# A change to a kernel

A Trainium2 kernel in raw Bass. Each change is traced through the code before it is run; then its result is given, and at the end why.

## The inputs

From the reference program:

~~~python
D_MODEL = 1024
BATCH = 1
SEQ = 512
DEPTH = 1
D_CONV = 1024
CONV_K = 31
D_RNN = 1280
LRU_HEADS = 16
LRU_BLOCK = D_RNN // LRU_HEADS
LRU_CONV_K = 4
LRU_C = 8.0
D_FF = ((int(math.ceil(8 * D_MODEL / 3)) + 255) // 256) * 256
IN_SPLITS = (2 * D_CONV, D_RNN, D_RNN, D_MODEL, D_MODEL)
D_IN = sum(IN_SPLITS)
EPS = 1e-6
D_FF_2 = 2816
N_MOD = 9
GLA_HEADS = 4
GLA_DK = D_MODEL // 2
GLA_DV = D_MODEL
GLA_HK = GLA_DK // GLA_HEADS
GLA_HV = GLA_DV // GLA_HEADS
GLA_RANK = 16
GLA_TAU = 16.0
GLA_CHUNK = 64
FOX_HEADS = 16
FOX_HD = D_MODEL // FOX_HEADS
FOX_W = FOX_HEADS * FOX_HD
Q_BLOCK = 128
SPLITS = (GLA_DK, GLA_DK, GLA_DV, GLA_RANK, GLA_DV, FOX_W, FOX_W, FOX_W, FOX_HEADS, D_MODEL, D_MODEL)
IN_COLS = 2 * GLA_DK + 2 * GLA_DV + GLA_RANK + 3 * FOX_W + FOX_HEADS + 2 * D_MODEL
_drawn_inputs = setup_inputs
def setup_inputs(seed=0):
    out = dict(first_inputs(seed))
    for name, value in second_inputs(seed + 1).items():
        if name != "x":
            out[name + "_2"] = value
    return out
def setup_inputs(seed=0):
    import zlib
    import numpy as np
    out = dict(_drawn_inputs(seed))
    spreads = {}
    factors = {'norm1_g': 4.742,
     'b_in': 2.683,
     'conv_dw_b': 10.443,
     'conv_ln_g': 28.54,
     'conv_ln_b': 29.64,
     'conv_b_out': 20.989,
     'lru_conv_b': 3.307,
     'lru_ba': 29.467,
     'lru_bx': 25.29,
     'norm2_g': 11.569,
     'norm_f_g': 2.668,
     'g_post_2': 3.064,
     'b_a_2': 4.912,
     'b_f_2': 52.408,
     'g_gla_2': 64.879,
     'w_pb_2': 4.3}
    for name, (base, spread) in spreads.items():
        noise = np.random.default_rng([zlib.crc32(name.encode()), seed]).standard_normal(out[name].shape)
        drawn = base * np.exp(spread * noise) if base else spread * noise
        out[name] = __import__('jax').numpy.asarray(drawn.astype(out[name].dtype))
    for name, factor in factors.items():
        out[name] = (out[name] * factor).astype(out[name].dtype)
    return out
~~~

## The kernel

This version passes the check below. Parts that the changes do not touch are left out, as marked.

~~~python
from contextlib import ExitStack
import concourse.bass as bass
from concourse import mybir
F32 = mybir.dt.float32
F32R = mybir.dt.float32r
I32 = mybir.dt.int32
U8 = mybir.dt.uint8
ACT = mybir.ActivationFunctionType
ALU = mybir.AluOpType
AX_X = mybir.AxisListType.X
ds = bass.ds
P = 128
T = 512
D = 1024
KD = D // P
# ... lines 16 to 20 left out
FA, FB = 12, 10
# ... lines 22 to 24 left out
FOX_HEADS, FOX_HD = 16, 64
# ... lines 26 to 33 left out
def make_plan():
    ffn = lambda n: [(f"gu{n}a", 4 * FA, 2 * FA), (f"dn{n}a", k_panels(FA, KD), KD),
# ... lines 36 to 65 left out
FILL_A = {n: 8 * i for i, n in enumerate(["h1", "u2", "hf1", "hf2", "hmix2", "ob", "hf3"])}
FILL_B = {}
# ... lines 68 to 70 left out
    FILL_B[_n] = _b
    _b += _c
NORM = {n: i for i, n in enumerate(["n1", "ln", "n2", "nf", "post1", "post2", "post3"])}
# ... lines 74 to 84 left out
def build(nc, stream, ada, xT, cols_d, consts_d, masks_d, wa2_d, out, spill_ga, spill_gb, spill_rv):
    ctx = ExitStack()
    with ctx:
        def sb(name, shape, dt=F32):
            return ctx.enter_context(nc.sbuf_tensor(name, shape, dt))
        def sem(name):
            return ctx.enter_context(nc.semaphore(name))
# ... lines 92 to 94 left out
        a_hi = sb("a_hi", [P, KD, T], F32R)
        a_lo = sb("a_lo", [P, KD, T], F32R)
        b_hi = sb("b_hi", [P, FA, T], F32R)
        b_lo = sb("b_lo", [P, FA, T], F32R)
# ... lines 99 to 104 left out
        sq = sb("sq", [P, 2, T])
        tmp = sb("tmp", [P, 2, T])
# ... lines 107 to 111 left out
        mods = sb("mods", [P, 72])
# ... lines 113 to 119 left out
        def col(name, k):
            at, n = COLS[name]
            return cols[:, at + k:at + k + 1] if isinstance(k, int) else cols[:, ds(k + at, 1)]
        def tiles(at, n):
            return G[:, at:at + n * T].rearrange("p (n t) -> p n t", t=T)
        X = tiles(X0, KD)
# ... lines 126 to 135 left out
        SIL = tiles(KD * T + 3 * D, 2)
# ... lines 137 to 147 left out
        RESET, LOW = sq[:, 0, :], sq[:, 1, :]
# ... lines 149 to 154 left out
        FHL, FLO = b_lo[:, 9, :], b_lo[32:48, 10, :]
        GA2, GB2 = tiles(12 * T, KD), tiles(B0, KD)
        QH = [tiles(8 * T, 4)[:, 0:2, :], tiles(B0 + 4 * T, 4)[:, 0:2, :]]
        KH = [tiles(8 * T, 4)[:, 2:4, :], tiles(B0 + 4 * T, 4)[:, 2:4, :]]
        ROWS, FROWS = [slice(0, 64), slice(64, 128)], [slice(64, 96), slice(32, 64)]
        def gb2(m):
            return GB2[:, (m + 4) % 8, :]
        def pa_out(m):
            return tiles(B0 + 8 * T, 3)[:, m, :] if m < 3 else tiles(8 * T, 4)[:, m - 3, :] if m < 7 else sq[:, 0, :]
# ... lines 164 to 169 stand in the diff
        pair = ctx.enter_context(nc.psum_tensor("bank6", [P, 2 * T], F32))
        bank += [pair[:, 0:T], pair[:, T:2 * T]]
        ADA_ACC = pair[:, :]
        AUX, BCAST = bank[4], bank[5]
        A5 = [G[:, S0 + j * T:S0 + (j + 1) * T] for j in (6, 7, 8)] + [XR[:, KR, LPAD:X_ST], a5[:, :]]
        IG = [AUX[:, :], BCAST[:, :], G[:, S0 + 5 * T:S0 + 6 * T], sq[:, 0, :], sq[:, 1, :]]
        SQUARED, SCANNED = bank[6][:, :], bank[7][:, :]
        def conv_banks(m):
            return (AUX[:, :], BCAST[:, :]) if m in (1, 3) else (bank[6][:, :], bank[7][:, :])
# ... lines 179 to 184 left out
        a_val, a_hi_w, opa = sem("a_val"), sem("a_hi_w"), sem("opa")
        b_val, b_hi_w, opb = sem("b_val"), sem("b_hi_w"), sem("opb")
        ld_x = [sem(f"ld_x_{i}") for i in range(4)]
        ld_c, ld_m, ld_w2, ld_ga, ld_x2 = (sem(f"ld_{n}") for n in ("c", "m", "w2", "ga", "x2"))
        ld_g2, ld_b2 = ([sem(f"ld_{n}2_{i}") for i in range(2)] for n in "gb")
        vchain = sem("vchain")
# ... lines 191 to 196 stand in the diff
        conv_added = sem("conv_added")
        mean_summed = sem("mean_summed")
        st_ready = sem("st_ready")
        bc_ready = sem("bc_ready")
        x_ready, scaled_y, root_out, x_pool = (sem(n) for n in ("x_ready", "scaled_y", "root_out", "x_pool"))
        x_odd, odd_scaled, even_scaled = (sem(n) for n in ("x_odd", "odd_scaled", "even_scaled"))
# ... lines 203 to 236 left out
            def next(self, ins):
                self.n += 1
                ins.then_inc(self.s, 1)
                self.eng.wait_ge(self.s, self.n if self.i is None else self.i * self.per + self.n)
# ... lines 241 to 252 left out
        def wait_used(eng, name, i, s):
            eng.wait_ge(used, i * per_turn(name)[0] + (PLAN[name][0] + s + 1 + SRING))
# ... lines 255 to 261 left out
        def wait_evac(eng, name, i, j):
            t = tile_no(name, j)
            eng.wait_ge(evac[t % 4], i * per_turn(name)[1] + (t // 4 + 2))
        def bank_of(name, j):
            return bank[tile_no(name, j) % 4]
        def evac_of(name, j):
            return evac[tile_no(name, j) % 4]
        block = ctx.enter_context(nc.Block())
        @block.sync
        def _(sp):
# ... lines 272 to 284 left out
            def ada_run(gu, mod0, turns):
                base = PLAN[gu][0] + 8
                with sp.Fori(0, turns) as i:
                    for s in range(8):
                        load(base, i, s)
                        if s == 0 and mod0 == 0:
                            sp.wait_ge(used, PLAN["mix"][0] + 2 + SRING)
# ... lines 292 to 304 left out
            for k in (0, 1, 2, 6, 3, 4, 7, 5):
# ... lines 306 to 309 left out
                sp.dma_start(out[:, k, :], X[:, k, :]).then_inc(out_done, 16)
            sp.wait_ge(out_done, 16 * KD)
        @block.gpsimd
        def _(pool):
            def low(i, s):
                pool.wait_ge(hi_done, i * 8 + (s + 1))
                pool.tensor_tensor(wlo[:, s % SRING, :], raw[:, s % RING, :], whi[:, s % SRING, :].bitcast(F32),
                                   ALU.subtract).then_inc(lo_done, 1)
# ... lines 318 to 325 left out
            def add_up(norm, k):
                pool.wait_ge(sq_ready, 8 * norm + k + 1)
                if k == 1:
                    pool.tensor_tensor(SQ_ACC, sq[:, 0, :], sq[:, 1, :], ALU.add).then_inc(sq_summed, 2)
                else:
                    pool.wait_ge(sq_summed, 8 * norm + k)
                    pool.tensor_tensor(SQ_ACC, SQ_ACC, sq[:, k % 2, :], ALU.add).then_inc(sq_summed, 1)
            pool.wait_ge(const_ready, 1)
            def add_odd(b, k):
                pool.wait_ge(odd_scaled, 4 * b + k // 2 + 1)
                pool.tensor_tensor(X[:, k, :], X[:, k, :], CROSS[:, k // 2 % 2, :], ALU.add).then_inc(x_odd, 1)
# ... lines 337 to 378 left out
            for j in range(2):
                pool.wait_ge(scaled_y, j + 1)
                pool.wait_ge(root_out, 1)
                pool.tensor_tensor(GSQ[:, j, :], GSQ[:, j, :], sq[:, 0, :], ALU.mult).then_inc(x_pool, 1)
                pool.wait_ge(x_pool, 2 * j + 1)
                pool.tensor_tensor(X[:, KD - 2 + j, :], X[:, KD - 2 + j, :], GSQ[:, j, :], ALU.add).then_inc(x_pool, 1)
        @block.scalar
        def _(act):
            own = Steps(act, achain)
            def split(name, i, s):
# ... lines 389 to 394 left out
                act.activation(whi[:, p % SRING, :], raw[:, p % RING, :], ACT.Copy).then_inc(hi_done, 1)
            def tick(name, i, s, n=2):
                for x in range(s, s + n):
                    split(name, i, x + AHEAD)
            def square(norm, k, value):
                if 8 * norm + k - 1 > 0:
                    act.wait_ge(sq_summed, 8 * norm + k - 1)
                act.activation(sq[:, k % 2, :], value, ACT.Square).then_inc(sq_ready, 1)
            def first_square(k, value):
                act.activation(SQ_FIRST[:, k, :], value, ACT.Square).then_inc(sq_ready, 1)
            def weighted_square(b, m):
                if m > 2:
                    act.wait_ge(gsq_added, 7 * b + m - 2)
                act.activation(GSQ[:, m % 2, :] if m else bank[7][:, :], Y[:, m, :], ACT.Square, scale=derived[:, 3 + b, m:m + 1])\
                   .then_inc(gsq_ready, 1)
            def round_a(fill, val, shift=None, name=None):
                between = {0: (0,), 5: (1, 2), 6: (3, 4)} if name in ("qka", "gu3a") else {0: (0,), 5: (1,), 6: (2,), 7: (3,)}
                for k in range(KD):
                    for x in between.get(k, ()):
                        tick(name, 0, x, 1)
                    act.wait_ge(a_val, val + k + 1)
                    if shift is None:
                        act.activation(a_hi[:, k, :], tmp[:, k % 2, :], ACT.Copy).then_inc(a_hi_w, 1)
                    else:
                        value = tmp[:, k % 2, :] if name == "gu2a" else bank[4][:, :]
                        act.activation(a_hi[:, k, :], value, ACT.Identity, bias=shift(k)).then_inc(a_hi_w, 1)
            def packed_tick(name, m, K):
                lo, hi = -(-m * K // 4), -(-(m + 1) * K // 4)
                tick(name, 0, lo, hi - lo)
            def wide_tick(name, i, j, begun=0):
                tick(name, i, *((begun, 5 - begun) if j == 0 else (4 + j, 1)))
            def ffn_gates(name, turns, begun=0):
                if begun:
                    gates_turn(name, 0, begun)
                with act.Fori(1 if begun else 0, turns) as i:
                    gates_turn(name, i)
# ... lines 431 to 436 stand in the diff
                       .then_inc(evac_of(name, 2 * pr), 1)
                    wide_tick(name, i, 2 * pr + 1)
                    wait_evac(act, name, i, 2 * pr + 1)
                    act.activation(b_hi[:, ds(i * 2 + pr, 1), :].rearrange("p a t -> p (a t)"), tmp[:, pr, :],
                                   ACT.Copy).then_inc(b_hi_w, 1)
            def ffn_down(name, K, norm, copy):
                for m in range(KD):
                    packed_tick(name, m, K)
                    if copy:
                        wait_used(act, name, 0, ((m + 1) * K - 1) // 4)
                        act.activation(Y[:, m, :], bank_of(name, m)[:, :], ACT.Copy).then_inc(evac_of(name, m), 1)
                    if norm is not None:
                        wait_evac(act, name, 0, m)
                        square(norm, m, (X if norm in (NORM["n2"], NORM["nf"]) else Y)[:, m, :])
                    if norm == NORM["post1"]:
                        weighted_square(0, m)
            def ffn(n, norm):
# ... lines 454 to 457 left out
            for j in range(4):
                act.dma_start(X[:, 2 * j:2 * j + 2, :], xT[:, 2 * j:2 * j + 2, :]).then_inc(ld_x[j], 16)
# ... lines 460 to 469 left out
            act.activation(lru_t[:, 1, :], lru_t[:, 0, :], ACT.Exp, scale=-1.0).then_inc(lam_e, 1)
            act.activation(small[:, 7, 0:8], cols[:, COLS["c_2"][0]:COLS["c_2"][0] + 8], ACT.Silu).then_inc(silc, 1)
# ... lines 472 to 474 left out
            def begin_taps(m):
# ... lines 476 to 481 left out
                act.activation(odd, U[:, m + 1, 1:1 + T], ACT.Copy, scale=col("conv_dw_w", 8 + m)).then_inc(first_taps, 1)
            for i in range(4):
                for pr in range(2):
# ... lines 485 to 488 left out
                    wait_used(act, "win", i, 5 + 2 * pr)
                    wait_evac(act, "win", i, 2 * pr - 4)
                    act.activation(R5[:, pr, :], bank[2 * pr + 1][:, :], ACT.Sigmoid,
                                   bias=col("b_in", 4 * i + 2 * pr + 1)).then_inc(evac[2 * pr + 1], 1)
# ... lines 493 to 501 left out
            def lru_gates(half):
                name = f"gates{half}"
                for o in range(10):
# ... lines 505 to 508 left out
                    if o == 1 and not half:
                        act.wait_ge(opb, FILL_B["xb"] + KR)
# ... lines 511 to 514 left out
                    act.activation(IG[m] if w else R5[:, m, :], bank_of(name, o)[:, :], ACT.Sigmoid,
                                   bias=col("lru_bx" if w else "lru_ba", n)).then_inc(evac_of(name, o), 1)
            def lru_decay(half, some):
                for m in some:
                    n = 5 * half + m
                    wait_evac(act, f"gates{half}", 0, 2 * m)
                    act.activation(A5[m], R5[:, m, :], ACT.Exp, scale=lru_c[:, 0, n:n + 1]).then_inc(achain, 1)
                    own.n += 1
                    act.wait_ge(achain, own.n)
                    act.activation(R5[:, m, :], R5[:, m, :], ACT.Tanh, scale=lru_c[:, 1, n:n + 1]).then_inc(decay, 1)
# ... lines 525 to 528 left out
            def first_gate(i, j):
# ... lines 530 to 535 left out
                act.activation(STG[m % 2], bank_of("ga", j)[:, :], ACT.Sigmoid, bias=col("b_in", 36 + m))\
                   .then_inc(evac_of("ga", j), 1)
                wait_evac(act, "ga", i, j)
                act.dma_start(spill_ga[:, m, :], STG[m % 2]).then_inc(stage_out[m % 2], 16)
            def second_gate(i, j):
# ... lines 541 to 543 left out
                act.activation(GB[:, m, :], bank_of("gb", j)[:, :], ACT.Sigmoid, bias=col("b_in", 44 + m))\
                   .then_inc(evac_of("gb", j), 1)
# ... lines 546 to 579 left out
            for j in range(4):
                second_gate(1, j)
                if j < 3:
                    tick("gb", 1, 5 + j, 1)
            for s in range(k_panels(KR, KD)):
                tick("lruo", 0, s, 1)
                if s == 1:
                    for j in range(2):
                        act.wait_ge(stage_out[j], 16 * KD // 2)
                    act.wait_ge(opb, FILL_B["yb"] + KR)
                    act.dma_start(GA[:, :, :], spill_ga).then_inc(ld_ga, 16)
                    act.dma_start(X[:, :, :], xT).then_inc(ld_x2, 16)
                if 6 <= s < 10:
                    for k in (2 * s - 12, 2 * s - 11):
                        act.wait_ge(centred, k + 1)
                        square(NORM["ln"], k, U[:, k, PAD:U_ST])
                for k in {11: (0,), 12: (1,), 13: (2, 3), 14: (4,), 15: (5,), 16: (6, 7)}.get(s, ()):
                    act.wait_ge(a_val, 8 + k + 1)
                    act.activation(tmp[:, k % 2, :], tmp[:, k % 2, :], ACT.Silu, bias=col("conv_ln_b", k)).then_inc(u_silu, 1)
            for m in range(KD + 1):
                if m < KD:
                    tick("convo", 0, 2 * m)
                if m:
                    act.wait_ge(b_val, m)
                    act.activation(b_hi[:, m - 1, :], tmp[:, (m - 1) % 2, :], ACT.Copy).then_inc(b_hi_w, 1)
# ... lines 605 to 616 stand in the diff
                act.activation(QK[:, t % 4 * 2 + t // 4, :], bank_of("qka", t)[:, :], ACT.Copy,
                               scale=float(P) ** -0.5 if t < 4 else 1.0).then_inc(evac_of("qka", t), 1)
            act.dma_start(wa2, wa2_d).then_inc(ld_w2, 16)
            tick("low", 0, 0)
            wait_used(act, "low", 0, 1)
            act.activation(LOW[0:16, :], AUX[0:16, :], ACT.Copy).then_inc(low_out, 1)
            act.activation(LOW[32:48, :], AUX[32:48, :], ACT.Identity, bias=cols[32:48, COLS["b_f_2"][0]:NCOLS])\
               .then_inc(low_out, 1)
            def softplus_step(func, scale, bias):
                for h in range(5):
                    rows = slice(0, P) if h < 4 else slice(32, 48)
                    src = LT[rows, h, :] if func != ACT.Abs else (LA[rows, h, :] if h < 4 else LOW[rows, :])
                    if func == ACT.Ln:
                        act.activation(LT[rows, h, :], src, func, scale=scale, bias=bias).then_inc(la_ln, 1)
                    else:
                        own.next(act.activation(LT[rows, h, :], src, func, scale=scale))
            for i in range(2):
                for s in range(8):
                    tick("va", i, s, 1)
                    if i == 0 and s < GLA_HEADS:
                        act.wait_ge(la_psum, s + 1)
                        act.activation(LA[:, s, :], bank[4 + s][:, :], ACT.Identity, bias=col("b_a_2", s)).then_inc(la_z, 1)
# ... lines 639 to 647 left out
                for t in range(4):
                    act.activation(VA[:, t, i * SOME:(i + 1) * SOME], bank_of("va", t)[:, :], ACT.Copy)\
                       .then_inc(evac_of("va", t), 1)
# ... lines 651 to 654 left out
            def first_exps(i):
                act.wait_ge(gla_first, i * len(GLA_FIRST) + 1)
                act.activation(EB, BC, ACT.Exp, scale=1 / TAU).then_inc(gla_exp_first, 1)
                act.wait_ge(gla_first, i * len(GLA_FIRST) + 3)
                m = P >> 1
                for half, scale in ((slice(0, m), -1 / TAU), (slice(m, 2 * m), 1 / TAU)):
                    v = E2[1].rearrange("p (n m) -> p n m", m=2 * m)[:, :, half]
                    act.activation(v, v, ACT.Exp, scale=scale).then_inc(gla_exp_first, 1)
            first_exps(0)
            with act.Fori(0, GLA_HEADS) as i:
# ... lines 665 to 669 left out
                def keep_rows(t):
                    wait_used(act, "rv", i, 7 if t < 4 else 2 * t + 1)
                    act.wait_ge(rows_out[t % 2], i * 64 + 16 * (t // 2 + 1))
                    act.activation(tmp[:, t % 2, :], bank_of("rv", t)[:, :], ACT.Copy).then_inc(evac_of("rv", t), 1)
# ... lines 674 to 677 left out
                for label in GLA_EXP:
# ... lines 679 to 695 left out
                    else:
# ... lines 697 to 700 left out
                        else:
                            wait_in("y")
                            ins = act.activation(ONH[:, ds(i, 1), arg, :].rearrange("p a e -> p (a e)"), out_ps, ACT.Copy,
                                                 scale=small[:, 6, arg:arg + 1])
# ... lines 705 to 721 left out
            def keep_qk(j):
                wait_used(act, "qkb", 0, 2 * j + 1)
                to = (KH if j % 2 else QH)[j // 2 % 2]
                for e in range(2):
                    ins = act.activation(to[ROWS[e], e, :], bank_of("qkb", j)[ROWS[e], :], ACT.Copy,
                                         scale=1.0 if j % 2 else FOX_HD ** -0.5)
                ins.then_inc(evac_of("qkb", j), 1)
# ... lines 729 to 735 left out
            for j in range(2):
# ... lines 737 to 740 left out
                for t in range(4):
                    v = R2[:, t, j * SOME:(j + 1) * SOME]
                    act.activation(v, v, ACT.Silu).then_inc(r_silu, 1)
# ... lines 744 to 746 left out
            for m in range(KD):
# ... lines 748 to 752 left out
                act.activation(b_hi[:, m, :], bank[4 + m % 2][:, :], ACT.Copy, scale=col("g_gla_2", m)).then_inc(b_hi_w, 1)
# ... lines 754 to 757 left out
            def operand_hi(m):
                wait_evac(act, "heads", 0, m)
                act.activation(a_hi[:, m, :], OB[:, m, :], ACT.Copy).then_inc(a_hi_w, 1)
            for s in range(STEPS):
                n = (s % 4 + 1) * P
                for u in (2 * s, 2 * s + 1):
# ... lines 764 to 766 left out
                    act.activation(PT[:, u % 2, 0:n], bank[4 + u % 2][:, 0:n], ACT.Copy).then_inc(fox_pt, 1)
# ... lines 768 to 791 left out
            for m in range(KD + 1):
                if m < KD:
                    tick("pb", 0, 2 * m)
# ... lines 795 to 799 left out
                if m:
                    act.wait_ge(b_val, KD + m)
                    act.activation(b_hi[:, m - 1, :], tmp[:, (m - 1) % 2, :], ACT.Copy).then_inc(b_hi_w, 1)
            for m in range(KD):
                tick("wout", 0, 2 * m)
                wait_used(act, "wout", 0, 2 * m + 1)
                act.activation(Y[:, m, :], bank_of("wout", m)[:, :], ACT.Copy).then_inc(evac_of("wout", m), 1)
# ... lines 807 to 813 stand in the diff
                   .then_inc(scaled_y, 1)
            act.wait_ge(bc_ready, 12)
            act.activation(sq[:, 0, :], bank[6][:, :], ACT.Copy).then_inc(root_out, 1)
        @block.tensor
        def _(pe):
            def panel(name, i, s, ks, out_ps, ops, first, last, q0=0, done=True, ready=None):
                p = PLAN[name][0] + s
# ... lines 821 to 830 left out
                if done:
# ... lines 832 to 835 left out
            OPA, OPB = (a_hi, a_lo), (b_hi, b_lo)
            def tile8(name, i, j, ops, ready, fill, wait_ops):
                bank_free(name, i, j)
                for h in range(2):
                    if wait_ops:
                        pe.wait_ge(ready, fill + 4 * h + 4)
                    panel(name, i, 2 * j + h, range(4 * h, 4 * h + 4), bank_of(name, j)[:, :], ops, h == 0, h == 1)
            def stage8(name, ops, ready, fill, turns):
                with pe.Fori(0, turns) as i:
                    for j in range(4):
                        tile8(name, i, j, ops, ready, fill, j == 0)
            def wide_turn(name, i, ops, ready, fill, halves=(0, 1), beside=None):
                for h in halves:
                    for j in range(4):
                        if h == 0:
                            bank_free(name, i, j)
                        panel(name, i, 4 * h + j, range(4 * h, 4 * h + 4), bank_of(name, j)[:, :], ops, h == 0, h == 1,
                              ready=(ready, fill) if j == 0 else None)
                        if beside:
                            beside(4 * h + j)
            def first_turn(name, ops, ready, fill, beside=None, late=False):
                for k in range(4 if late else 2):
                    for j in range(4):
                        if k == 0:
# ... lines 860 to 865 stand in the diff
                              ready=(ready, fill))
                    for k in (6, 7):
                        for j in range(4):
                            panel(name, 0, 4 + j, (k,), bank_of(name, j)[:, :], ops, False, k == KD - 1, q0=k - 4,
                                  done=k == KD - 1, ready=(ready, fill) if j == 0 else None)
                    return
# ... lines 872 to 877 stand in the diff
                    first_turn(name, ops, ready, fill, late=late)
                with pe.Fori(max(later, 1), turns) as i:
                    wide_turn(name, i, ops, ready, fill)
            def tile_packed(name, m, K, ops, ready, fill, beside=None):
                bank_free(name, 0, m)
                k = 0
                while k < K:
                    f = m * K + k
                    n = min(4 - f % 4, K - k)
                    if m == 0:
                        pe.wait_ge(ready, fill + k + n)
                    panel(name, 0, f // 4, range(k, k + n), bank_of(name, m)[:, :], ops, k == 0, k + n == K,
                          q0=f % 4, done=(f + n) % 4 == 0)
                    if beside and (f + n) % 4 == 0:
                        beside(f // 4)
                    k += n
            def sum_tile(k, value, done):
# ... lines 895 to 897 left out
                if done is not None:
                    mm.then_inc(done, 1)
            def sum_up(norm):
                pe.wait_ge(sq_summed, 8 * norm + KD - 1)
                sum_tile(0, SQ_ACC, None)
                sum_square(norm, KD - 1)
# ... lines 904 to 911 left out
            def sums_between(b, norm):
# ... lines 913 to 915 left out
                sum_at(AUX, 0, sq[:, (KD - 1) % 2, :]).then_inc(sq_summed, 1)
# ... lines 917 to 932 left out
            def sum_both(k):
                pe.wait_ge(sq_ready, 8 * NORM["nf"] + k + 1)
# ... lines 935 to 938 left out
            def keep_warm(n, where=7):
                for _ in range(n):
                    pe.matmul(bank[where][:, 0:P], ones[:, :], ones[:, :], start=True, stop=True)
            def broadcast(n, src=small[:, 1, 0:4], dst=BCAST, warm=0):
                keep_warm(warm)
                pe.wait_ge(st_ready, n)
                for j in range(4):
                    mm = pe.matmul(dst[:, j * P:(j + 1) * P], src[:, j:j + 1].to_broadcast([P, P]), ident,
                                   start=j == 0, stop=j == 3, skip_group_check=True)
                mm.then_inc(bc_ready, 1)
            def ffn(n, norm, ada_mods, fill):
                for half, K in (("a", FA), ("b", FB)):
# ... lines 951 to 953 left out
                    if with_ada:
                        m0 = 0 if half == "a" else 6
                        def ada_sum(turns_done):
                            pe.wait_ge(ada_used, turns_done * 8 + (8 * m0 + ADA_SLOTS))
                            for j in range(8):
                                mm = pe.matmul(AUX[:, 8 + j:9 + j], ADA_SUM[:, j * P:(j + 1) * P], ones[:, 0:1],
# ... lines 960 to 966 stand in the diff
                            wide_turn(name, i, OPA, opa, fill, beside=lambda n: ada_sum(i) if n == 2 else None)
                        ada_sum(with_ada)
                    if turns > with_ada:
                        first = 0 if half == "a" and not with_ada else 1
                        if not first:
                            first_turn(name, OPA, opa, fill, late=n == 3)
                        with pe.Fori(max(with_ada, 1 - first), turns) as i:
                            wide_turn(name, i, OPA, opa, fill)
                    name = f"dn{n}{half}"
                    for m in range(KD):
                        tile_packed(name, m, K, OPB, opb, FILL_B[f"ffn{n}{half}"])
# ... lines 978 to 983 left out
                else:
                    sum_up(norm)
            pe.wait_ge(const_ready, 1)
            keep_warm(14)
# ... lines 988 to 991 left out
            def lru_gates(half):
                name = f"gates{half}"
                for o in range(10):
# ... lines 995 to 997 left out
                    pe.wait_ge(opb, FILL_B["xb"] + 5 * half + ks[-1] + 1)
# ... lines 999 to 1001 left out
            for i in range(2):
                wide_turn("ga", i, OPA, opa, FILL_A["h1"])
            lru_gates(1)
            for i in range(2):
                wide_turn("gb", i, OPA, opa, FILL_A["h1"])
            def statistics(p):
# ... lines 1008 to 1012 left out
                if p == 4:
                    pe.wait_ge(ix_done, KR)
                    broadcast(2)
                if 6 <= p < 10:
                    for k in (2 * p - 12, 2 * p - 11):
                        sum_square(NORM["ln"], k)
                if p == 10:
                    broadcast(3)
            for m in range(KD):
                tile_packed("lruo", m, KR, OPB, opb, FILL_B["yb"], statistics)
            for m in range(KD):
# ... lines 1024 to 1032 stand in the diff
            keep_warm(6)
            ffn(2, NORM["post1"], False, FILL_A["hf2"])
            two_roots(7)
            def row_panel(name, i, k, ops):
                hi, lo = ops
                p = PLAN[name][0] + k
                pe.wait_ge(lo_done, i * per_turn(name)[0] + (p + 1 + RING))
                for j in range(4):
# ... lines 1041 to 1043 left out
                    out_ps = bank_of(name, j)[:, :]
# ... lines 1045 to 1049 left out
            fill = FILL_A["hmix2"]
            wide_stage("qka", OPA, opa, fill, 2, late=True)
            for h in range(2):
                panel("low", 0, h, range(4 * h, 4 * h + 4), AUX[:, :], OPA, h == 0, h == 1)
            row_panel("va", 0, 0, OPA)
# ... lines 1055 to 1063 left out
            with pe.Fori(0, GLA_HEADS) as i:
                def wait_in(what):
                    pe.wait_ge(gla_in, i * len(GLA_IN) + (GLA_IN.index(what) + 2))
                def beside(l):
# ... lines 1068 to 1124 left out
            def qk_half(q):
# ... lines 1126 to 1128 left out
                panel("qkb", 0, q // 2, (k, k + 1), bank_of("qkb", j)[:, :], OPA, k == 0, k == 6, q0=k % 4,
                      done=q % 2 == 1)
# ... lines 1131 to 1140 left out
            for m in range(KD):
                if m % 4 == 0:
                    pe.wait_ge(r_prod, m + 4)
                if m >= 2:
                    pe.wait_ge(opb, FILL_B["oa"] + m - 1)
# ... lines 1146 to 1155 left out
            def turned(u):
                if u < 2:
                    pe.wait_ge(opb, FILL_B["oa"] + KD - 1 + u)
# ... lines 1159 to 1164 left out
            for s in range(STEPS):
# ... lines 1166 to 1173 left out
                else:
                    if s == STEPS - 8:
                        pe.wait_ge(opb, FILL_B["oa"] + KD)
# ... lines 1177 to 1196 left out
        def _(dve):
            own = Steps(dve, vchain)
            stat = [0]
            filled = {"a": 0, "b": 0}
# ... lines 1201 to 1226 left out
            def lo_a(fill, k, shift=None, at=None):
                dve.wait_ge(a_hi_w, FILL_A[fill] + k + 1)
                if shift is None:
                    ins = dve.tensor_tensor(a_lo[:, k, :], tmp[:, k % 2, :], a_hi[:, k, :].bitcast(F32), ALU.subtract)
                else:
                    ins = dve.scalar_tensor_tensor(out=a_lo[:, k, :], in0=tmp[:, k % 2, :] if at is None else at, scalar=shift(k),
                                                   in1=a_hi[:, k, :].bitcast(F32), op0=ALU.add, op1=ALU.subtract)
                ins.then_inc(opa, 1)
            def operand_a(fill, scale, shift=None):
                for k in range(KD + 1):
                    if k < KD:
                        if k > 1:
                            dve.wait_ge(opa, FILL_A[fill] + k - 1)
                        dve.scalar_tensor_tensor(out=tmp[:, k % 2, :], in0=X[:, k, :], scalar=scale(k), in1=BCAST[:, :],
                                                 op0=ALU.mult, op1=ALU.mult).then_inc(a_val, 1)
                    if k:
                        lo_a(fill, k - 1, shift)
                filled["a"] = FILL_A[fill] + KD
            def ada_block(i, mod0, s):
                slot = s % ADA_SLOTS
                dve.wait_ge(ada_landed[slot], i * (16 * 8 // ADA_SLOTS) + (16 * 8 // ADA_SLOTS * mod0 + 16 * (s // ADA_SLOTS + 1)))
                c = small[:, 7, s:s + 1]
                if s == 0:
                    ins = dve.tensor_scalar(ADA_ACC, ADA[:, slot, :], c, None, ALU.mult)
                else:
                    ins = dve.scalar_tensor_tensor(out=ADA_SUM if s == 7 else ADA_ACC, in0=ADA[:, slot, :], scalar=c,
# ... lines 1253 to 1259 stand in the diff
                dve.tensor_tensor(tmp[:, pr, :], SIL[:, pr, :], bank_of(name, 2 * pr + 1)[:, :], ALU.mult)\
                   .then_inc(evac_of(name, 2 * pr + 1), 1)
                dve.wait_ge(b_hi_w, i * 2 + (at + pr + 1))
                dve.tensor_tensor(b_lo[:, ds(i * 2 + pr, 1), :].rearrange("p a t -> p (a t)"), tmp[:, pr, :],
                                  b_hi[:, ds(i * 2 + pr, 1), :].rearrange("p a t -> p (a t)").bitcast(F32),
                                  ALU.subtract).then_inc(opb, 1)
            def derive():
                for b in range(3):
                    own.next(dve.scalar_tensor_tensor(
                        out=derived[:, b, :], in0=mods[:, 24 * b + 8:24 * b + 16], scalar=1.0,
                        in1=cols[:, COLS["g_pre_2"][0] + 8 * b:COLS["g_pre_2"][0] + 8 * b + 8], op0=ALU.add, op1=ALU.mult))
                    own.next(dve.scalar_tensor_tensor(
                        out=derived[:, 3 + b, :], in0=mods[:, 24 * b + 16:24 * b + 24], scalar=1.0 if b == 1 else 0.5,
# ... lines 1273 to 1275 left out
            def cross(b, name, m):
                wait_evac(dve, name, 0, m)
                own.next(dve.scalar_tensor_tensor(out=CROSS[:, m % 2, :] if m else bank[6][:, :], in0=Y[:, m, :],
                                                  scalar=derived[:, 3 + b, m:m + 1], in1=X[:, m, :], op0=ALU.mult,
# ... lines 1280 to 1291 left out
            def ffn(n, with_ada):
                for half, K in (("a", FA), ("b", FB)):
# ... lines 1294 to 1326 left out
                    for m in range(KD):
# ... lines 1328 to 1333 left out
                        dve.tensor_tensor(acc[:, m, :], acc[:, m, :], bank_of(name, m)[:, :], ALU.add)\
                           .then_inc(evac_of(name, m), 1)
# ... lines 1336 to 1380 left out
            def conv_taps(m, lo, hi):
                dst = U[:, m, PAD:U_ST]
                even, odd = conv_banks(m)
                for k in range(lo, hi):
# ... lines 1385 to 1398 left out
                    if k == TAPS - 1:
                        own.all()
                        dve.tensor_tensor(dst, even, tmp[:, 0, :], ALU.add).then_inc(conv_done, 1)
# ... lines 1402 to 1415 left out
            def lru_conv(m):
# ... lines 1417 to 1427 left out
                dve.tensor_copy(b_hi[:, m, :], dst).then_inc(b_hi_w, 1)
                dve.wait_ge(b_hi_w, m + 1)
                dve.tensor_tensor(b_lo[:, m, :], dst, b_hi[:, m, :].bitcast(F32), ALU.subtract).then_inc(opb, 1)
# ... lines 1431 to 1444 left out
            def lru_scan(half):
                for m in range(5):
# ... lines 1447 to 1451 left out
                    if n:
                        dve.wait_ge(opb, FILL_B["yb"] + n)
# ... lines 1454 to 1456 left out
                    dve.tensor_copy(b_hi[:, n, :], SCANNED).then_inc(b_hi_w, 1)
                    dve.wait_ge(b_hi_w, KR + n + 1)
                    dve.tensor_tensor(b_lo[:, n, :], SCANNED, b_hi[:, n, :].bitcast(F32), ALU.subtract).then_inc(opb, 1)
                dve.wait_ge(opb, FILL_B["yb"] + 5 * half + 5)
# ... lines 1461 to 1472 left out
            def gate_recurrent(m):
                wait_used(dve, "lruo", 0, ((m + 1) * KR - 1) // 4)
                wait_evac(dve, "gb", m // 4, m % 4)
                dve.tensor_tensor(GB[:, m, :], bank_of("lruo", m)[:, :], GB[:, m, :], ALU.mult)\
                   .then_inc(evac_of("lruo", m), 1)
# ... lines 1478 to 1482 left out
            for k in range(KD):
                dve.tensor_tensor(U[:, k, PAD:U_ST], U[:, k, PAD:U_ST], BCAST[:, :], ALU.subtract).then_inc(centred, 1)
            gate_recurrent(1)
            norm_stat(NORM["ln"])
            for k in range(KD + 1):
                if k < KD:
                    if k > 1:
                        dve.wait_ge(opa, FILL_A["u2"] + k - 1)
                    dve.scalar_tensor_tensor(out=tmp[:, k % 2, :], in0=U[:, k, PAD:U_ST], scalar=col("conv_ln_g", k),
                                             in1=BCAST[:, :], op0=ALU.mult, op1=ALU.mult).then_inc(a_val, 1)
                if k:
                    dve.wait_ge(u_silu, k)
                    dve.tensor_copy(a_hi[:, k - 1, :], tmp[:, (k - 1) % 2, :]).then_inc(a_hi_w, 1)
# ... lines 1496 to 1498 left out
            filled["a"] = FILL_A["u2"] + KD
# ... lines 1500 to 1503 left out
            for m in range(KD + 1):
                if m < KD:
                    if m > 1:
                        dve.wait_ge(opb, FILL_B["mix"] + m - 1)
                    wait_used(dve, "convo", 0, 2 * m + 1)
                    dve.scalar_tensor_tensor(out=tmp[:, m % 2, :], in0=bank_of("convo", m)[:, :], scalar=col("conv_b_out", m),
                                             in1=GA[:, m, :], op0=ALU.add, op1=ALU.mult).then_inc(evac_of("convo", m), 1)
                    wait_evac(dve, "convo", 0, m)
                    wait_evac(dve, "lruo", 0, m)
                    dve.tensor_tensor(tmp[:, m % 2, :], tmp[:, m % 2, :], GB[:, m, :], ALU.add).then_inc(b_val, 1)
                if m:
                    dve.wait_ge(b_hi_w, FILL_B["mix"] + m)
                    dve.tensor_tensor(b_lo[:, m - 1, :], tmp[:, (m - 1) % 2, :], b_hi[:, m - 1, :].bitcast(F32),
# ... lines 1517 to 1528 stand in the diff
            r1, sum2, r12 = (small[:, r, 0:4] for r in (4, 6, 5))
            rsqrt(sums[:, :, 0], 4, 1.0 / D)
            own.next(dve.tensor_copy(r1, small[:, 1, 0:4]))
            own.next(dve.tensor_tensor(sum2, sums[:, :, 1], r1, ALU.mult))
            own.next(dve.tensor_tensor(sum2, sum2, r1, ALU.mult))
            own.next(dve.tensor_copy(X_SUM, sum2))
# ... lines 1535 to 1538 left out
            operand_a("hf2", lambda k: derived[:, 6, k:k + 1], lambda k: mods[:, k:k + 1])
            dve.wait_ge(bc_ready, stat[0])
            for k in range(KD):
                dve.scalar_tensor_tensor(out=X[:, k, :], in0=X[:, k, :], scalar=col("norm_f_g", k), in1=bank[6][:, :],
                                         op0=ALU.mult, op1=ALU.mult).then_inc(x_ready, 1)
            dve.wait_ge(x_ready, KD)
            def residual(b):
                for k in range(KD - 1):
                    t = (bank[0], bank[1], bank[2], bank[3], bank[7], AUX)[k % 6]
                    if k < KD - 2:
                        ins = dve.scalar_tensor_tensor(out=t[:, :], in0=Y[:, k, :], scalar=derived[:, 3 + b, k:k + 1],
                                                       in1=BCAST[:, :], op0=ALU.mult, op1=ALU.mult)
# ... lines 1551 to 1557 left out
                    if k:
                        t = (bank[0], bank[1], bank[2], bank[3], bank[7], AUX)[k - 1]
                        dve.tensor_tensor(X[:, k - 1, :], X[:, k - 1, :], t[:, :], ALU.add).then_inc(x_ready, 1)
# ... lines 1561 to 1574 left out
            def next_block(b, fill):
# ... lines 1576 to 1581 left out
                def added(k):
                    dve.wait_ge(even_scaled, 4 * b + k // 2 + 1)
                    dve.tensor_tensor(X[:, k, :], X[:, k, :], bank[7][:, :], ALU.add).then_inc(x_ready, 1)
                def value(k):
# ... lines 1586 to 1589 left out
                    if k:
                        dve.wait_ge(opa, FILL_A[fill] + k)
# ... lines 1592 to 1636 left out
            dve.tensor_tensor(FLO, f_log, FHL[32:48, :].bitcast(F32), ALU.subtract).then_inc(f_split, 1)
# ... lines 1638 to 1752 left out
            def keep_heads(p):
                dve.wait_ge(fox_o, 4 * p + 4)
                dve.tensor_copy(OB[:, p, :], bank_of("heads", p)[:, :]).then_inc(evac_of("heads", p), 1)
            def operand_lo(m):
                dve.wait_ge(a_hi_w, FILL_A["ob"] + m + 1)
                dve.tensor_tensor(a_lo[:, m, :], OB[:, m, :], a_hi[:, m, :].bitcast(F32), ALU.subtract).then_inc(opa, 1)
            def keep_pa(m):
                wait_used(dve, "pa", 0, 2 * m + 1)
                dve.tensor_copy(pa_out(m), bank_of("pa", m)[:, :]).then_inc(evac_of("pa", m), 1)
# ... lines 1762 to 1772 left out
            for m in range(KD):
                dve.wait_ge(b_hi_w, FILL_B["oa"] + m + 1)
                dve.scalar_tensor_tensor(out=b_lo[:, m, :], in0=bank[4 + m % 2][:, :], scalar=col("g_gla_2", m),
                                         in1=b_hi[:, m, :].bitcast(F32), op0=ALU.mult, op1=ALU.subtract).then_inc(opb, 1)
# ... lines 1777 to 1804 left out
            for m in range(KD + 1):
                if m < KD:
# ... lines 1807 to 1810 left out
                    dve.wait_ge(opb, FILL_B["merged"] + m - 1)
                    dve.tensor_tensor(tmp[:, m % 2, :], bank_of("pb", m)[:, :], gb2(m), ALU.mult)\
                       .then_inc(evac_of("pb", m), 1)
                    wait_evac(dve, "pb", 0, m)
                    dve.tensor_tensor(tmp[:, m % 2, :], tmp[:, m % 2, :], GA2[:, m, :], ALU.add).then_inc(b_val, 1)
                if m:
                    dve.wait_ge(b_hi_w, FILL_B["merged"] + m)
                    dve.tensor_tensor(b_lo[:, m - 1, :], tmp[:, (m - 1) % 2, :], b_hi[:, m - 1, :].bitcast(F32),
                                      ALU.subtract).then_inc(opb, 1)
# ... lines 1820 to 1879 left out
    at = np.cumsum([0, 512, 512, 1024, 16, 1024, 1024, 1024, 1024, 16, 1024, 1024])
# ... lines 1881 to 1926 left out
~~~

## The check

Each version is built for the chip and then run in the instruction-level simulator with its race detector on. The run must end, and the outputs must be finite and agree with the reference within bounds. A version can fail by a data race, a semaphore race, a deadlock, NaN or inf, wrong values, a read of memory that it has not written, or a refusal by the build. The simulator fills memory that was never written with NaN and refuses most reads of bytes that still belong to an earlier tile.

## Change 1, to the kernel above

~~~diff
--- before.py
+++ after.py
@@ -164,6 +164,7 @@
         assert B0 + 11 * T <= G_END and 20 * T <= X0
         SQ_FIRST = tiles(S0, KD)
         SQ_ACC = tmp[:, 1, :]
+        ROOT_ROW = sq[:, 1, :]
         CA, BA, CROSS, GSQ = G[:, 8 * T:9 * T], G[:, 9 * T:10 * T], tiles(10 * T, 2), tiles(12 * T, 2)
         X_SUM, ROOT1, ROOT2, SUM_T = small[:, 5, 8:12], small[:, 4, 8:12], small[:, 4, 12:16], small[:, 6, 8:12]
         bank = [ctx.enter_context(nc.psum_tensor(f"bank{i}", [P, T], F32)) for i in range(6)]
@@ -191,6 +192,7 @@
         achain = sem("achain")
         const_ready = sem("const_ready")
         sq_ready = sem("sq_ready")
+        silued, gated = sem("silued"), sem("gated")
         sq_summed = sem("sq_summed")
         pair_ready = sem("pair_ready")
         gsq_ready, gsq_added, cross_ready, between = (sem(n) for n in ("gsq_ready", "gsq_added", "cross_ready", "between"))
@@ -431,6 +433,15 @@
             def gates_turn(name, i, begun=0):
                 for pr in range(2):
                     wide_tick(name, i, 2 * pr, begun)
+                    if name in ("gu1a", "gu1b"):
+                        done = i * 2 + (FILL_B["ffn" + name[2:]] - FILL_B["ffn1a"] + pr + 1)
+                        wait_evac(act, name, i, 2 * pr)
+                        act.activation(SIL[:, pr, :], SIL[:, pr, :], ACT.Silu).then_inc(silued, 1)
+                        wide_tick(name, i, 2 * pr + 1)
+                        act.wait_ge(gated, done)
+                        act.activation(b_hi[:, ds(i * 2 + pr, 1), :].rearrange("p a t -> p (a t)"), tmp[:, pr, :],
+                                       ACT.Copy).then_inc(b_hi_w, 1)
+                        continue
                     wait_used(act, name, i, 4 + 2 * pr)
                     wait_evac(act, name, i, 2 * pr + 1 - 4)
                     act.activation(SIL[:, pr, :], bank_of(name, 2 * pr)[:, :], ACT.Silu)\
@@ -605,12 +616,13 @@
             for m in range(KD):
                 tick("mix", 0, 2 * m)
                 wait_evac(act, "mix", 0, m)
+                act.activation(a_hi[:, m, :], X[:, m, :], ACT.Copy, scale=col("norm2_g", m)).then_inc(a_hi_w, 1)
                 square(NORM["n2"], m, X[:, m, :])
-            round_a("hf1", 16, name="gu1a")
+            tick("gu1a", 0, 0, 4)
             ffn(1, NORM["nf"])
-            round_a("hf2", 24, lambda k: mods[:, k:k + 1], "gu2a")
+            round_a("hf2", 16, lambda k: mods[:, k:k + 1], "gu2a")
             ffn(2, NORM["post1"])
-            round_a("hmix2", 32, lambda k: mods[:, 24 + k:25 + k], "qka")
+            round_a("hmix2", 24, lambda k: mods[:, 24 + k:25 + k], "qka")
             for t in range(8):
                 wide_tick("qka", t // 4, t % 4, 5 if t == 0 else 0)
                 wait_used(act, "qka", t // 4, 4 + t % 4)
@@ -807,7 +819,7 @@
                 wait_evac(act, "wout", 0, m)
                 square(NORM["post2"], m, Y[:, m, :])
                 weighted_square(1, m)
-            round_a("hf3", 40, lambda k: mods[:, 48 + k:49 + k], "gu3a")
+            round_a("hf3", 32, lambda k: mods[:, 48 + k:49 + k], "gu3a")
             ffn(3, NORM["post3"])
             for j in range(2):
                 act.activation(GSQ[:, j, :], Y[:, KD - 2 + j, :], ACT.Copy, scale=derived[:, 5, KD - 2 + j:KD - 1 + j])\
@@ -860,6 +872,8 @@
                             bank_free(name, 0, j)
                         panel(name, 0, j, (k,), bank_of(name, j)[:, :], ops, k == 0, False, q0=k, done=k == 3,
                               ready=(ready, fill) if j == 0 else None)
+                    if beside and k == 1:
+                        beside[0]()
                 if late:
                     for k, j in ((4, 0), (4, 1), (5, 0), (5, 1), (4, 2), (4, 3), (5, 2), (5, 3)):
                         panel(name, 0, 4 + j, (k,), bank_of(name, j)[:, :], ops, False, False, q0=k - 4, done=False,
@@ -872,6 +886,8 @@
                 for j in range(4):
                     panel(name, 0, j, (2, 3), bank_of(name, j)[:, :], ops, False, False, q0=2,
                           ready=(ready, fill) if j == 0 else None)
+                if beside:
+                    beside[1]()
                 wide_turn(name, 0, ops, ready, fill, (1,))
             def wide_stage(name, ops, ready, fill, turns, later=0, late=False):
                 if not later:
@@ -960,7 +976,7 @@
                                                start=(j == 0), stop=(j == 7), skip_group_check=True)
                             mm.then_inc(ada_psum, 1)
                         if half == "a":
-                            first_turn(name, OPA, opa, fill)
+                            first_turn(name, OPA, opa, fill, (lambda: sum_up(NORM["n2"]), lambda: broadcast(4)))
                         else:
                             wide_turn(name, 0, OPA, opa, fill)
                         with pe.Fori(1, with_ada) as i:
@@ -1024,9 +1040,6 @@
                 tile8("convo", 0, m, OPA, opa, FILL_A["u2"], m == 0)
             for m in range(KD):
                 tile8("mix", 0, m, OPB, opb, FILL_B["mix"], m == 0)
-            sum_up(NORM["n2"])
-            broadcast(4, warm=5)
-            keep_warm(10)
             ffn(1, NORM["nf"], True, FILL_A["hf1"])
             broadcast(5, src=small[:, 5, 0:4], warm=12)
             broadcast(6, src=small[:, 4, 0:4], dst=bank[6])
@@ -1253,7 +1266,26 @@
                                                    in1=ADA_ACC, op0=ALU.mult, op1=ALU.add)
                 ins.then_inc(ada_used, 1)
                 dve.wait_ge(ada_used, i * 8 + (8 * mod0 + s + 1 + ADA_SLOTS))
+            def scaled_pair(name, i, pr, at):
+                done = i * 2 + (at - FILL_B["ffn1a"] + pr + 1)
+                wait_used(dve, name, i, 4 + 2 * pr)
+                dve.tensor_tensor(SIL[:, pr, :], bank_of(name, 2 * pr)[:, :], ROOT_ROW, ALU.mult)\
+                   .then_inc(evac_of(name, 2 * pr), 1)
+                wait_used(dve, name, i, 5 + 2 * pr)
+                dve.wait_ge(opb, i * 2 + (at + pr - 1))
+                dve.tensor_tensor(tmp[:, pr, :], bank_of(name, 2 * pr + 1)[:, :], ROOT_ROW, ALU.mult)\
+                   .then_inc(evac_of(name, 2 * pr + 1), 1)
+                dve.wait_ge(silued, done)
+                wait_evac(dve, name, i, 2 * pr + 1)
+                dve.tensor_tensor(tmp[:, pr, :], SIL[:, pr, :], tmp[:, pr, :], ALU.mult).then_inc(gated, 1)
+                dve.wait_ge(b_hi_w, i * 2 + (at + pr + 1))
+                dve.tensor_tensor(b_lo[:, ds(i * 2 + pr, 1), :].rearrange("p a t -> p (a t)"), tmp[:, pr, :],
+                                  b_hi[:, ds(i * 2 + pr, 1), :].rearrange("p a t -> p (a t)").bitcast(F32),
+                                  ALU.subtract).then_inc(opb, 1)
             def gate_pair(name, i, pr, at):
+                if name in ("gu1a", "gu1b"):
+                    scaled_pair(name, i, pr, at)
+                    return
                 wait_evac(dve, name, i, 2 * pr)
                 wait_used(dve, name, i, 5 + 2 * pr)
                 dve.wait_ge(opb, i * 2 + (at + pr - 1))
@@ -1517,12 +1549,21 @@
                                       ALU.subtract).then_inc(opb, 1)
             filled["b"] = FILL_B["mix"] + KD
             dve.wait_ge(ld_x2, 16)
+            def unscaled_lo(k):
+                dve.wait_ge(a_hi_w, FILL_A["hf1"] + k + 1)
+                wait_evac(dve, "mix", 0, k)
+                dve.scalar_tensor_tensor(out=a_lo[:, k, :], in0=X[:, k, :], scalar=col("norm2_g", k),
+                                         in1=a_hi[:, k, :].bitcast(F32), op0=ALU.mult, op1=ALU.subtract).then_inc(opa, 1)
             for m in range(KD):
                 wait_used(dve, "mix", 0, 2 * m + 1)
                 dve.tensor_tensor(X[:, m, :], X[:, m, :], bank_of("mix", m)[:, :], ALU.add)\
                    .then_inc(evac_of("mix", m), 1)
+                if m:
+                    unscaled_lo(m - 1)
+            unscaled_lo(KD - 1)
+            filled["a"] = FILL_A["hf1"] + KD
             norm_stat(NORM["n2"])
-            operand_a("hf1", lambda k: col("norm2_g", k))
+            own.next(dve.tensor_copy(ROOT_ROW, BCAST[:, :]))
             ffn(1, True)
             dve.wait_ge(sq_summed, 8 * (NORM["nf"] + 1))
             sums = AUX[:, 0:8].rearrange("p (j w) -> p j w", w=2)
~~~

### Trace

1. The diff in order.
 - ROOT_ROW names sq[:, 1, :].
 - Semaphores `silued` and `gated` are new.
 - ACT `gates_turn` gets a branch for gu1a/gu1b: Silu in place on SIL, then b_hi from tmp.
 - The ACT mix loop writes a_hi[m] from X[m]. `round_a("hf1")` becomes `tick("gu1a", 0, 0, 4)`. The `round_a` bases 24, 32, 40 become 16, 24, 32.
 - `first_turn` calls beside[0] after k == 1 and beside[1] before half 1. Only gu1a is seen passing them: `sum_up` (AUX) and `broadcast(4)` (bank 5).
 - Those two calls and the warm matmuls after mix go.
 - DVE gets `scaled_pair`, `unscaled_lo` and the copy of BCAST into ROOT_ROW. `operand_a("hf1")` goes.

2. Algebra. Can the root be applied after the matmul? hf1 has no shift, `norm2_g` is per partition and the root is per token, which is the free axis of both operand and output. W·(g x r) = (W·g x) r column by column. DVE multiplies both gate and up banks by ROOT_ROW, and Silu acts on the scaled gate. The values agree.

3. a_val counts. n1 gives 8; u2 gives 9..16, matching ACT's `8 + k + 1`. hf1 no longer increments, so hf2 covers 17..24 (base 16), hmix2 25..32 (base 24). "ob" uses no a_val, so hf3 has base 32. All three bases moved by 8. opa and a_hi_w still gain 8 for hf1, so FILL_A stays right: `unscaled_lo(0)` waits for 17 and `unscaled_lo(7)` for 24.

4. a_hi overwritten during mix. Could PE still read u2? ACT writes a_hi[m] after `wait_evac(act, "mix", 0, m)`. DVE increments that after `wait_used(dve, "mix", 0, 2 * m + 1)`, and PE issued every convo tile before mix. The TensorE page has matmuls complete in program order, so convo is finished. The a_lo write follows the same wait. X[m] is complete for ACT by evac, and `unscaled_lo` has its own `wait_evac` for the DVE read-after-write. For k = 7 the waits are the same. Nothing is left open.

5. Does DVE's new wait in the mix loop make a cycle? At m = 5 DVE needs a_hi[4]. ACT's iteration 4 needs evac 4, already given, plus the square of 3, which waits for Pool sums as before. PE tile 8 would be the first to need evac 4, so DVE stays ahead of PE's bank reuse. No edge points back to DVE's iteration 5.

6. PE order. PE runs k = 0 and 1 of four gu1a tiles, then `sum_up`. That waits for sq_summed 8·norm+7, which Pool supplies from squares ACT issued in the mix loop: k = 1 adds 2, k = 2..6 add one each, in total 7. ACT queues those squares before the new four ticks. Weight panels 0..3 need ticks whose waits on PE concern only mix panels. PE then runs ks (2, 3) and `broadcast(4)`, whose st_ready comes from DVE `norm_stat`. DVE reaches it after `unscaled_lo(7)`, which needs only ACT's mix loop. The four ticks ask at most what the old `round_a` asked for before a_hi[7], when half 1 could not have finished. Pool's program around these points is left out, but its adds previously finished before any gu1a panel was used, and that still suffices.

7. begun. The old `between` for gu1a was {0: (0,), 5: (1,), 6: (2,), 7: (3,)}, four ticks 0..3. The new call covers the same s = 0..3, so the later `wide_tick(..., begun)` neither skips nor repeats a panel.

8. ROOT_ROW storage. Who else uses sq[:, 1, :]? Square 7 of n2 lies there, read by PE in `sum_square`. PE's increment takes sq_summed to 8·(norm+1), on which the statistics depend. The broadcast comes after it in PE order, so the copy cannot overtake the read. Pool's last read of row 1 is k = 5, counted in the 7. BCAST is read directly after `norm_stat`, as the ln code does. `own.next` makes DVE wait for the copy before reading the row. The next writer is ACT's nf square 1, after evac of dn1b tile 1, itself after every gu1b pair on DVE. Could ADA_SUM be sq? Its definition is left out, though SIL begins 3·D after KD·T, which fits ADA storage in G.

9. Pair handshake, i = 0, pr = 0 in gu1a. DVE waits for used 4, writes SIL[0], increments evac[0]. ACT's `wait_evac(act, name, i, 2 * pr)` sees it and applies Silu; silued = 1. DVE waits for used 5, writes tmp[0], increments evac[1], then waits for silued 1 and its own evac, multiplies; gated = 1. ACT waits for 1, writes b_hi; DVE waits on b_hi_w, writes b_lo. pr = 1 uses value 2. At i = 3: 7 and 8; last turn i = 5: 11 and 12. gu1b starts at FILL_B difference FA = 12, so 13, matching. The bases agree on both engines.

10. Reuse. At i = 1, pr = 0, SIL[0] is overwritten by DVE after it waited on b_hi_w, which follows gated, hence after Silu and the product. tmp[0] waits opb ≥ at+1, the lo of pair 0. tmp[1] was SQ_ACC, whose PE read precedes the statistics. gu2a's ACT write of SIL comes after ACT's last gated wait. These hold.

11. Cycle through banks or ADA? Evac of banks 0 and 2 moves from ACT to DVE. PE turn i needs DVE's turn i−1; DVE's turn i−1 needs PE's turn i−1 and `ada_sum(i-1)`, which needs DVE blocks of earlier turns only. ACT ticks before each wait sit where they sat, and its new evac wait needs only used 4+2·pr. The chain moves forward. The exact interleaving of `ada_block` and `gate_pair` is left out.

12. Legality. DVE products have one PSUM and one SBUF input; Silu is in place in SBUF; the ACT scale is a [P,1] pointer. `sum_up` uses AUX and broadcast bank 5, apart from tiles in banks 0..3. The removed warm matmuls only wrote bank 7, which DVE then overwrites as ADA_ACC.

13. No fault was found. The riskiest new access is the ROOT_ROW write over square 7, closed by PE's sq_summed increment followed by the broadcast; next is DVE's tmp reuse, closed by the opb wait. Unseen Pool and ADA lines keep some doubt. The forecast is a pass.

Verdict before the run: it passes the check (chance of passing: 83 in 100).

### Result

The version passed the check. It also gave the right result on a Trainium2 chip.

## Why change 1 passed

A near version deadlocked:

~~~text
DeadlockException: Deadlock detected!
simulate(): machine quiescent with 29 timeline(s) still parked — deadlock:
  core 0 I-1351: parked on SemWait { wait: SyncWait { sync_type: semaphore, id: 108, ant_name: Some("hi_done"), wait_mode: sem_ge_reg, wait_value: None, wait_reg: Some("Pool_tmp_1348") }, receive_overhead_ns: 35 }
  core 0 I-14800: parked on SemWait { wait: SyncWait { sync_type: semaphore, id: 116, ant_name: Some("a_hi_w"), wait_mode: sem_ge_imm, wait_value: Some(25), wait_reg: None }, receive_overhead_ns: 7 }
[cut]
~~~

From that version to this one:

~~~diff
--- before.py
+++ after.py
@@ -621,7 +621,7 @@
             tick("gu1a", 0, 0, 4)
             ffn(1, NORM["nf"])
-            round_a("hf2", 24, lambda k: mods[:, k:k + 1], "gu2a")
+            round_a("hf2", 16, lambda k: mods[:, k:k + 1], "gu2a")
             ffn(2, NORM["post1"])
-            round_a("hmix2", 32, lambda k: mods[:, 24 + k:25 + k], "qka")
+            round_a("hmix2", 24, lambda k: mods[:, 24 + k:25 + k], "qka")
             for t in range(8):
                 wide_tick("qka", t // 4, t % 4, 5 if t == 0 else 0)
@@ -820,5 +820,5 @@
                 square(NORM["post2"], m, Y[:, m, :])
                 weighted_square(1, m)
-            round_a("hf3", 40, lambda k: mods[:, 48 + k:49 + k], "gu3a")
+            round_a("hf3", 32, lambda k: mods[:, 48 + k:49 + k], "gu3a")
             ffn(3, NORM["post3"])
             for j in range(2):
~~~

The easiest place to break was the shared count `a_val`. `operand_a("hf1", ...)` raised it 8 times, and the change removes that call: ACT now writes `a_hi` from `X` directly, and `unscaled_lo` raises only `opa`. After h1 and u2 the count therefore stands at 16 when hf2 begins, so `round_a("hf2", 16, ...)` must wait for 17 to 24, then hmix2 from 24 and hf3 from 32.

`FILL_A` must not move, because hf1 still adds 8 to both `a_hi_w` and `opa`.

The near version kept base 24. ACT waits for `a_val` 25 at k = 0. DVE raises the count to 17 and 18, then `lo_a` waits for `a_hi_w` at `FILL_A["hf2"] + 1` = 25. ACT would supply that only after its own wait. The message names this wait: `a_hi_w`, value 25, at I-14800. The Pool wait on `hi_done` at I-1351 is likely starved by ACT's missing splits. The ACT wait on `a_val` is not in the uncut part, so it is read from the code.

The bases of hmix2 and hf3 were also 8 too high there; neither was reached, so their effect alone is not run. The deciding rule comes from the code: where a wait must see its own stage's increments of a cumulative semaphore, its base must equal the increments made before that stage. The passing run holds with the moved bases.

The trace in hindsight. The forecast was right. Step 3 decided it: it recounted `a_val` to 16 before hf2 and kept `FILL_A` unchanged, which is exactly where the near version hung.

Step 12 is false in "DVE products have one PSUM and one SBUF input": the product of `SIL[:, pr, :]` and `tmp[:, pr, :]` in `scaled_pair` has two SBUF inputs, as `unscaled_lo` has. Step 11 is too narrow in "its new evac wait needs only used 4+2·pr": the increment comes from DVE, which runs it behind its earlier waits, such as the `b_hi_w` wait of the pair before. ACT supplies that one earlier in its own order, so no cycle follows from it.

Step 6 on Pool's program, step 8 on the increment inside `sum_square` and on `ADA_SUM`, step 9 on the `FILL_B` difference and step 11 on the interleaving with `ada_block` rested on left-out lines. The pass settles these doubts for the simulated run.

To carry over. When a change removes a stage that raised a cumulative semaphore, recount each later wait base on it, and separately check the semaphores that the replacement still raises by the old amount.
